# A change to a kernel

A Trainium2 kernel in Tile. Each change is traced through the code before it is run; then its result is given, and at the end why.

## The inputs

From the reference program:

~~~python
D_MODEL = 1024
BATCH = 1
SEQ = 128
DEPTH = 2
DEC_BATCH = 1
DEC_SEQ = 512
PAST_LEN = 128
GRID_W = 64
N_MIXERS = 2
N_MLA = (DEPTH + 1) // 2
N_FOURIER = DEPTH // 2
N_HEADS = 8
QK_NOPE = 128
QK_ROPE = 64
V_DIM = 128
Q_LORA = 512
KV_LORA = 256
AXIS_FREQS = QK_ROPE // 4
ROPE_THETA = 10000.0
N_FGROUPS = 4
FGROUP_DIM = D_MODEL // N_FGROUPS
D_FF = 2816
N_MOD = 9
Q_BLOCK = 128
EPS = 1e-6
ATTN_SCALE = 1.0 / math.sqrt(QK_NOPE + QK_ROPE)
kernel_name = "mla_fnet_macaron_dit_step"
_drawn_inputs = setup_inputs
def setup_inputs(seed: int = 0) -> dict:
    key = jax.random.key(seed)
    ks = jax.random.split(key, 24)
    f32 = jnp.float32
    D = D_MODEL
    nrm = lambda k, shape, s: (jax.random.normal(k, shape, f32) * s)
    return {
        "x_prompt": nrm(ks[0], (BATCH, SEQ, D), 1.0),
        "x_sample": nrm(ks[1], (DEC_BATCH, DEC_SEQ, D), 1.0),
        "cache_ckv": nrm(ks[2], (DEC_BATCH, N_MLA, PAST_LEN, KV_LORA), 1.0),
        "cache_kpe": nrm(ks[3], (DEC_BATCH, N_MLA, PAST_LEN, QK_ROPE), 1.0),
        "c": nrm(ks[4], (DEC_BATCH, D), 1.0),
        "c_ctx": nrm(ks[5], (D,), 1.0),
        "w_mod": nrm(ks[6], (DEPTH, D, N_MOD * D), 0.5 * D ** -0.5),
        "b_mod": nrm(ks[7], (DEPTH, N_MOD * D), 0.01),
        "norm_g": 1.0 + nrm(ks[8], (DEPTH, 3, D), 0.05),
        "ffn_wg": nrm(ks[9], (DEPTH, 2, D, D_FF), D ** -0.5),
        "ffn_wu": nrm(ks[10], (DEPTH, 2, D, D_FF), D ** -0.5),
        "ffn_wd": nrm(ks[11], (DEPTH, 2, D_FF, D), D_FF ** -0.5),
        "mla_w_dq": nrm(ks[12], (N_MLA, D, Q_LORA), D ** -0.5),
        "mla_q_norm": 1.0 + nrm(ks[13], (N_MLA, Q_LORA), 0.05),
        "mla_w_uq": nrm(ks[14], (N_MLA, Q_LORA, N_HEADS * (QK_NOPE + QK_ROPE)), Q_LORA ** -0.5),
        "mla_w_dkv": nrm(ks[15], (N_MLA, D, KV_LORA + QK_ROPE), D ** -0.5),
        "mla_kv_norm": 1.0 + nrm(ks[16], (N_MLA, KV_LORA), 0.05),
        "mla_w_ukv": nrm(ks[17], (N_MLA, KV_LORA, N_HEADS * (QK_NOPE + V_DIM)), KV_LORA ** -0.5),
        "mla_w_o": nrm(ks[18], (N_MLA, N_HEADS * V_DIM, D), (N_HEADS * V_DIM) ** -0.5),
        "fourier_w": nrm(ks[19], (N_FOURIER, D, D), D ** -0.5),
        "fourier_b": nrm(ks[20], (N_FOURIER, D), 0.01),
        "final_norm": 1.0 + nrm(ks[21], (D,), 0.05),
    }
def setup_inputs(seed=0):
    import zlib
    import numpy as np
    out = dict(_drawn_inputs(seed))
    spreads = {}
    factors = {'cache_ckv': 6.644, 'cache_kpe': 8.0, 'b_mod': 3.95, 'mla_q_norm': 8.0, 'fourier_b': 8.0}
    for name, (base, spread) in spreads.items():
        noise = np.random.default_rng([zlib.crc32(name.encode()), seed]).standard_normal(out[name].shape)
        drawn = base * np.exp(spread * noise) if base else spread * noise
        out[name] = __import__('jax').numpy.asarray(drawn.astype(out[name].dtype))
    for name, factor in factors.items():
        out[name] = (out[name] * factor).astype(out[name].dtype)
    return out
~~~

## The kernel

This version passes the check below. Parts that the changes do not touch are left out, as marked.

~~~python
import math
from contextlib import ExitStack
import numpy as np
import concourse.bass as bass
import concourse.tile as tile
from concourse import mybir
from concourse.masks import make_identity
from concourse._compat import with_exitstack
F32 = mybir.dt.float32
F32R = mybir.dt.float32r
I32 = mybir.dt.int32
AF = mybir.ActivationFunctionType
ALU = mybir.AluOpType
AX = mybir.AxisListType
P = 128
D = 1024
KT = D // P
NS = 512
NP = 128
NT = NS + NP
NA = 384
NB = NT - NA
NX = NA + 2
NY = NB + 2
# ... lines 25 to 29 left out
SCALE = 1.0 / math.sqrt(192.0)
UNIT = 2048
RAW = 1024
CHUNKS = (4, 4, 2, 4, 4, 4)
MAGIC = float(0x5F3759DF)
SWAP = [(i + 16) % 32 for i in range(32)]
C_BMOD = 0
C_NG = C_BMOD + 2 * NMOD * KT
C_FN = C_NG + 2 * 3 * KT
C_QN = C_FN + KT
C_KN = C_QN + 4
# ... lines 41 to 47 stand in the diff
    def feed(self, d, H):
        k = self.k
        x = k.xs(d, H)
        if d < KT - 1:
            self.acc[H] = k.add_square(self.acc[H], x, H)
        else:
            self.acc[H] = [self.acc[H], k.add_square(None, x, H)]
        t = k.half(H, F32)
        k.nc.scalar.activation(t, x, AF.Copy, scale=k.cst[:, C_FN + d : C_FN + d + 1])
        self.xg[H].append(t)
    def finish(self, H):
        self.task[H] = self.k.spawn(self.k.final(self.xg[H], self.acc[H], H))
class Units:
    def __init__(self, k):
# ... lines 62 to 74 stand in the diff
        raws = []
        for c in range(0, cols, RAW):
            e = min(RAW, cols - c)
            raw = self.k.raw()
            nc.sync.dma_start(raw[:, :e], ap[:, c : c + e])
# ... lines 80 to 85 stand in the diff
                eng.tensor_tensor(
                    lo[:, c + o : c + o + w],
                    raw[:, o : o + w],
                    hi[:, c + o : c + o + w].bitcast(F32),
                    op=ALU.subtract,
                )
        return hi, lo
    def get(self):
        if not self.ready:
            self.prefetch()
        return self.ready.pop(0).join()
# ... lines 97 to 110 left out
class Norm:
# ... lines 112 to 122 left out
    def feed(self, d, H):
        k = self.k
        if not self.started:
            self.started = True
            k.need_mod((self.l, 3 * self.i), (self.l, 3 * self.i + 1))
        self.scale(d, H)
        if H == self.carrier:
            self.extend(d)
        self.square(d, H)
    def scale(self, d, H):
        k, nc = self.k, self.k.nc
        sc = k.mod[self.l][3 * self.i + 1]
        x = k.xs(d, H)
        hi, lo = (k.tah(), k.tah()) if H == 0 else (k.tbh(), k.tbh())
        for cols, c in k.parts(H):
            s = sc[:, d, c : c + 1]
            nc.scalar.activation(hi[:, cols], x[:, cols], AF.Copy, scale=s)
            k.mark = nc.vector.scalar_tensor_tensor(
                lo[:, cols], x[:, cols], s, hi[:, cols].bitcast(F32), ALU.mult, ALU.subtract
            )
        self.h[H][d] = (hi, lo)
    def extend(self, d):
        nc = self.k.nc
        sh = self.k.mod[self.l][3 * self.i][:, d, :]
        cols = slice(NA, NX) if self.carrier == 0 else slice(NB, NY)
        hi, lo = self.h[self.carrier][d]
        nc.scalar.copy(hi[:, cols], sh)
        nc.gpsimd.tensor_tensor(lo[:, cols], sh, hi[:, cols].bitcast(F32), op=ALU.subtract)
    def square(self, d, H):
        self.acc[H] = self.k.add_square(self.acc[H], self.k.xs(d, H), H, self.adder)
    def finish(self, H):
        self.task[H] = self.k.spawn(self.k.rstd(self.acc[H], H, D, not self.columns, *self.pauses[H]))
    def later(self, H, pace=500):
        self.feeds[H] = self.k.spawn(self.feed_all(H, pace))
    def feed_all(self, H, pace):
        for d in range(KT):
            yield pace
            self.feed(d, H)
        self.finish(H)
    def get(self, H):
        if self.feeds[H] is not None:
            self.feeds[H].join()
        return self.h[H]
    def r(self, H):
        self.get(H)
        return self.task[H].join()
class Kern:
    def __init__(self, tc, ctx, io):
        self.tc = tc
        self.nc = tc.nc
        self.io = io
# ... lines 174 to 177 left out
        self.cpool = ent(tc.tile_pool(name="cst", bufs=1))
        self.apool = ent(tc.tile_pool(name="apool", bufs=40))
        self.bpool = ent(tc.tile_pool(name="bpool", bufs=46))
        self.ppool = ent(tc.tile_pool(name="ppool", bufs=3))
        self.rpool = ent(tc.tile_pool(name="rpool", bufs=3))
        self.wpool = ent(tc.tile_pool(name="wpool", bufs=3))
        self.spool = ent(tc.tile_pool(name="spool", bufs=4))
# ... lines 185 to 190 left out
    def name(self, s):
        self.n += 1
        return f"{s}_{self.n}"
    def raw(self):
        return self.rpool.tile([P, RAW], F32, tag="raw", name=self.name("raw"))
    def ta(self, dt=F32R):
        return self.tah(dt)[:, :NA]
    def tah(self, dt=F32R):
        return self.apool.tile([P, NX], dt, tag="a", name=self.name("a"))
    def tb(self, dt=F32R):
        return self.tbh(dt)[:, :NB]
    def tbh(self, dt=F32R):
        return self.bpool.tile([P, NY], dt, tag="b", name=self.name("b"))
    def half(self, H, dt=F32R):
        return self.ta(dt) if H == 0 else self.tb(dt)
    def small(self, w, dt=F32):
        return self.spool.tile([P, w], dt, tag=f"sm{w}", name=self.name("sm"))
    def bank(self):
        return self.ps1.tile([P, 512], F32, tag="t", name=self.name("t"))
    def bank2(self):
        return self.ps2.tile([P, 1024], F32, tag="s", name=self.name("s"))
    def const(self, shape, name, dt=F32):
        return self.cpool.tile(shape, dt, tag=name, name=name)
    def open_phase(self, name):
        self.phase = self.tc.tile_pool(name=self.name(name), bufs=1)
        return self.phase.__enter__()
# ... lines 217 to 223 left out
    def tick(self, ns):
        self.now += ns
        for t in list(self.tasks):
            while not t.done and t.wake <= self.now:
                t.step()
            if t.done and t in self.tasks:
                self.tasks.remove(t)
    def mm3(self, out, terms, n, first=True, last=True):
        mm = self.nc.tensor.matmul
        end = len(terms) - 1
        for i, ((wh, wl), (xh, xl)) in enumerate(terms):
            mm(out, wh, xh, start=first and i == 0, stop=False)
            mm(out, wh, xl, start=False, stop=False)
            mm(out, wl, xh, start=False, stop=last and i == end)
            if i < end:
                self.tick(3 * n / 2.35)
        self.last = 3 * n / 2.35
    def split(self, src, hi, lo, eng=None):
        self.nc.scalar.copy(hi, src)
        i = (eng or self.nc.vector).tensor_tensor(lo, src, hi.bitcast(F32), op=ALU.subtract)
        if eng is None:
            self.mark = i
        else:
            self.pmark = i
    def add_square(self, acc, src, H, eng=None):
        sq = self.half(H, F32)
        self.nc.scalar.activation(sq, src, AF.Square)
        if acc is None:
            return sq
        i = (eng or self.nc.gpsimd).tensor_tensor(acc, acc, sq, op=ALU.add)
        if eng is None:
            self.pmark = i
        return acc
    def rstd(self, acc, H, dim, bcast=True, lag=6000, gap=4200, copy=True):
        nc = self.nc
        n = NA if H == 0 else NB
        nb = n // P
        accs = acc if isinstance(acc, list) else [acc]
        yield lag
        st = self.bank()
        for j in range(nb):
            for i, a in enumerate(accs):
                nc.tensor.matmul(
                    st[:, j : j + 1],
# ... lines 268 to 273 left out
        nc.vector.tensor_scalar(v, st[:, :nb], 1.0 / dim, EPS, ALU.mult, ALU.add)
        y = self.spool.tile([P, 4], F32, tag="rstd", name=self.name("rstd"), bufs=6)[:, :nb]
# ... lines 276 to 278 left out
        yield max(0, gap - 1500)
        dgs = []
        for j in range(nb):
            dg = self.spool.tile([P, P], F32, tag="dg", name=self.name("dg"), bufs=3)
            nc.vector.tensor_scalar(dg, self.ident, y[:, j : j + 1], None, ALU.mult)
            dgs.append(dg)
        yield min(gap, 1500)
        ps = self.bank()
        for j in range(nb):
            nc.tensor.matmul(ps[:, j * P : (j + 1) * P], self.ones, dgs[j], start=True, stop=True)
        if not copy:
            return ps[:, :n]
        r = self.half(H, F32)
        nc.scalar.copy(r, ps[:, :n])
        return r
    def xs(self, d, H):
        return self.x[d][:, 0:NA] if H == 0 else self.x[d][:, NA:NT]
    def parts(self, H):
        return [(slice(0, NA), 0)] if H == 0 else [(slice(0, P), 0), (slice(P, NB), 1)]
    def mod_finish(self, l, m, ds=slice(0, KT)):
        nc = self.nc
        t = self.mod[l][m]
        o = C_BMOD + (l * NMOD + m) * KT
        b = self.cst[:, o + ds.start : o + ds.stop]
        for c in range(2):
            nc.vector.tensor_tensor(t[:, ds, c], t[:, ds, c], b, op=ALU.add)
            if m % 3 == 1:
                o = C_NG + (l * 3 + m // 3) * KT
                g = self.cst[:, o + ds.start : o + ds.stop]
# ... lines 308 to 317 stand in the diff
            if not self.modpre:
                self.modidle = self.modstop
                if self.modstop:
                    yield 0
                    continue
                self.mod_load()
            (l, m, d), raw = self.modpre.pop(0)
            self.mod_load()
            for c in range(2):
                yield paces[l, m]
                with self.tc.issue_after(self.mark.ins):
                    nc.vector.tensor_tensor_reduce(
                        self.junk,
                        raw,
                        self.crow[:, c * D : (c + 1) * D],
                        1.0,
                        0.0,
                        ALU.mult,
                        ALU.add,
                        self.mod[l][m][:, d, c : c + 1],
                    )
            if d == KT - 1:
                self.mod_finish(l, m)
                self.mod_ready.add((l, m))
    def mod_load(self):
# ... lines 343 to 345 left out
        raw = self.wmt[self.modn % 2]
        self.modn += 1
        self.nc.sync.dma_start(raw, self.io["wm"][l, m * KT + d])
        self.modpre.append(((l, m, d), raw))
# ... lines 350 to 362 left out
        if all(lm in self.mod_ready for lm in lms):
# ... lines 364 to 370 left out
    def keep_warm(self, n):
        ps = self.bank()
        for i in range(n):
            self.nc.tensor.matmul(ps[:, :P], self.ones, self.ones, start=True, stop=True)
    def mod_steps(self, m, d0, nd, tiles, pace):
        nc = self.nc
        w = nd * P // 4
        nb = w // P
        ps = self.bank()
        k = 0
        for t, nk in tiles:
            yield pace
            for i in range(nk):
                for j in range(4):
                    o = i * nd * P + j * w
# ... lines 386 to 393 left out
        row = self.ppool.tile([P, NT], F32, tag="p", name=self.name("row"))
        nc.scalar.copy(row[:, :w], ps[:, :w])
        tr = self.bank()
        for b in range(nb):
            nc.tensor.transpose(tr[:, b * P : (b + 1) * P], row[:, b * P : (b + 1) * P], self.ident)
        for b in range(nb):
            nc.vector.tensor_copy(
                self.mod[0][m][:, d0 + b : d0 + nd : nb, :],
                tr[:, b * P : (b + 1) * P].rearrange("p (j x) -> p j x", x=32)[:, :, 0:2],
            )
        self.mod_finish(0, m, slice(d0, d0 + nd))
    def add_x(self, ps, d, H, gate, nxt=None):
        for cols, c in self.parts(H):
            xd = self.xs(d, H)[:, cols]
            self.mark = self.nc.vector.scalar_tensor_tensor(
                xd, ps[:, cols], gate[:, d, c : c + 1], xd, ALU.mult, ALU.add
            )
        if nxt is not None:
            nxt.feed(d, H)
# ... lines 413 to 428 left out
    def scaled(self, ps, nrm, H):
# ... lines 430 to 432 left out
        bias = None
        if H == nrm.carrier:
            bias = self.spool.tile([P, 2, 2], F32, tag="gub", name=self.name("gub"), bufs=6)
# ... lines 436 to 445 left out
        for cols, c in self.parts(H):
# ... lines 447 to 450 left out
        hi, lo = self.half(H), self.half(H)
        self.split(g, hi, lo)
        return hi, lo
    def gate_up(self, w, nrm, H):
        ps = self.bank2()
        self.products(ps, w, nrm, H, [(k, m) for k in range(KT) for m in range(2)])
        gu, bias = self.scaled(ps, nrm, H)
        return gu, bias
    def gate_up_all(self, ws, nrm, gA, gB, free):
        c = nrm.carrier
        first = []
        for w in ws:
            gu, bias = self.gate_up(w, nrm, 0)
# ... lines 464 to 468 left out
    def gate_up_rest(self, ws, nrm, first, gA, gB, free):
        c = nrm.carrier
        for w, (guA, biasA) in zip(ws, first):
            gu, bias = self.gate_up(w, nrm, 1)
# ... lines 473 to 477 left out
    def down(self, wds, gs, H, gate, nxt=None):
        n = NA if H == 0 else NB
        for d in range(KT):
            ps = self.bank()[:, :n]
            terms = []
# ... lines 483 to 491 left out
    def ffn(self, l, i, nrm, nxt, begin=None):
        gm = (l, 2 if i == 0 else 8)
        gate = self.mod[l][gm[1]]
        u = self.units
        for ch, nf in enumerate(CHUNKS):
            last = ch == len(CHUNKS) - 1
# ... lines 498 to 500 left out
            for q in range(len(gA), nf, 2):
                if last and q == nf - 2:
                    self.mods_stop()
                ws = [u.get() for _ in range(min(2, nf - q))]
# ... lines 505 to 510 left out
    def project(self, w, base, h, H, mt, ext=False):
        n = NX if ext and H == 0 else (NA if H == 0 else NB)
        wh, wl = w
        ps = self.bank()[:, :n]
        nk = len(h)
        terms = []
# ... lines 517 to 523 left out
        ps = self.project(w, 0, nrm.get(H), H, mt, True)
# ... lines 525 to 531 left out
    def rope(self, ps, H, bias=None):
        nc = self.nc
        cos, sin = self.rtab[H]
# ... lines 535 to 543 left out
        nc.vector.tensor_tensor(a, q, cos, op=ALU.mult)
        nc.vector.tensor_tensor(sw, sw, sin, op=ALU.mult)
# ... lines 546 to 548 left out
    def mla(self, nrm, nxt):
        nc = self.nc
        u = self.units
        io = self.io
        gate = self.mod[0][5]
# ... lines 554 to 563 left out
        bias = {}
        cq = [[None] * 4, [None] * 4]
        tcq = [None, None]
        for H in range(2):
# ... lines 568 to 584 left out
        kp = [
            tuple(pool.tile([P, NA], F32R, name=f"kp{i}{H}", tag=f"kp{i}{H}") for H in range(2)) for i in range(2)
# ... lines 587 to 597 left out
        for H in range(2):
# ... lines 599 to 609 left out
        for H in range(2):
# ... lines 611 to 645 left out
        def k_nope(wu, hd):
            kk = []
            for H in range(2):
                tkv[H].join()
                ps = self.bank()[:, :NA]
                terms = []
# ... lines 652 to 660 left out
        def values(wv):
            v = []
            for t in range(6):
                H, c = (0, t * P) if t < 3 else (1, (0, 256, 128)[t - 3])
                ps = self.bank()[:, :256]
                terms = []
# ... lines 667 to 683 left out
        def softmax(sp, ncols, sc):
# ... lines 685 to 691 left out
            rs = self.small(1)
# ... lines 693 to 762 left out
        def prompt_v(st, hd, pt, ot):
            po = self.bank()[:, :P]
# ... lines 765 to 767 left out
        def oproj(ot, wo, H, nxt=None):
            for d in range(KT):
                ps = self.bank()[:, : W[H]]
                terms = []
# ... lines 772 to 793 left out
        def begin(pr):
            wu = u.get()
            S = [[None, None], [None, None]]
            begun.update(wu=wu, S=S)
            for H in range(2):
                rope_q(wu, H, S)
                yield
            q = q_nope(wu, 0, [0])
            yield
            begun["q"] = q + q_nope(wu, 0, [1])
            yield
        for pr in range(4):
            ot = [[(self.ta(), self.ta()), (self.tb(), self.tb())] for _ in range(2)]
            if pr == 0:
                wu = u.get()
                S = [[None, None], [None, None]]
# ... lines 810 to 821 left out
            else:
                wu = u.get()
                S = [[None, None], [None, None]]
# ... lines 825 to 829 left out
            st = {"S": S}
            st["q"], st["k"] = [q0, None], [k0, k1]
            p0 = [scores(st, 0, 0), scores(st, 0, 1)]
            if pr > 0:
                q1 = q_nope(wu, 1)
            else:
                k1 = k_nope(wu, 1)
                u.prefetch()
                st["v"] = values(u.get())
            st["q"][1], st["k"][1] = q1, k1
            t0 = transposed(p0)
            p1 = [scores(st, 0, 2), scores(st, 0, 3)]
            if pr > 0:
                wv = u.get()
                u.prefetch()
                st["v"] = values(wv)
            u.prefetch()
            weighted(st, 0, 0, t0, ot)
            t1 = transposed(p1)
            p2 = [scores(st, 1, 0), scores(st, 1, 1)]
            f(4 if pr else 1)
            weighted(st, 0, 1, t1, ot)
            t2 = transposed(p2)
            p3 = [scores(st, 1, 2), scores(st, 1, 3)]
            f(4 if pr else 1)
            weighted(st, 1, 0, t2, ot)
            t3 = transposed(p3)
            pp = [scores(st, 0, 4), scores(st, 1, 4)]
            f(2 if pr else 1)
            weighted(st, 1, 1, t3, ot)
            f(2 if 0 < pr < 3 else 1)
            tp = [prompt_t(p) for p in pp]
            f(2 if 0 < pr < 3 else 1)
            for hd in range(2):
                prompt_v(st, hd, tp[hd], ot)
            if pr < 3:
                f(100)
            if pr > 0:
                u.prefetch()
            wo = u.get()
            fill += [oproj(ot, wo, H, nxt if pr == 3 else None) for H in range(2)]
        f(100)
        u.prefetch(2)
        self.close_phase()
    def fourier(self, nrm, nxt):
# ... lines 875 to 912 stand in the diff
            r = rl[t]
            ps = self.bank()[:, :256]
            terms = []
            for k in range(2):
                hh, hl = nrm.get(H)[2 * g + k]
                s = slice(k * 256, (k + 1) * 256)
                terms.append(((hh[:, c : c + P], hl[:, c : c + P]), (t1[0][:, s], t1[1][:, s])))
            self.mm3(ps, terms, 256)
            y = nrm.r(H)[:, c // P : c // P + 1]
            if t < 4:
                hi, lo = self.tb(), self.tb()
# ... lines 924 to 1019 stand in the diff
        nc = self.nc
        if H == 0:
            r = yield from self.rstd(acc, H, D, True, 1300, 1600)
            for d in range(KT):
                nc.vector.tensor_tensor(xg[d], xg[d], r, op=ALU.mult)
                nc.sync.dma_start(self.io["o_y"][d][:, :NA], xg[d])
                yield 1000
            return
        r = yield from self.rstd(acc, H, D, True, 0, 0, False)
        outs = [self.raw().rearrange("p (d n) -> p d n", n=NB) for _ in range(2)]
        for d in range(KT):
            out = outs[d // 4]
            nc.vector.tensor_tensor(out[:, d % 4], xg[d], r, op=ALU.mult)
            if d % 2 == 1:
                o = self.io["o_y"][d - 1 : d + 1, :, NA:].rearrange("d p n -> p d n")
                nc.sync.dma_start(o, out[:, d % 4 - 1 : d % 4 + 1])
    def run(self):
        nc = self.nc
        io = self.io
        u = self.units
        for l in range(2):
            for i in range(2):
                if i == 1 and l == 0:
                    u.add(io["dq"][0])
                    u.add(io["dq"][1])
                    u.add(io["dkv"])
                    u.add(io["kpe"], 1024)
                    u.add(io["uq"][0])
                    u.add(io["uv"][0], 512)
                    for p in range(1, 4):
                        if p == 1:
                            u.add(io["uq"][p])
                        u.add(io["wo"][p - 1])
                        if p > 1:
                            u.add(io["uq"][p])
                        u.add(io["uv"][p], 512)
                    u.add(io["wo"][3])
# ... lines 1057 to 1065 stand in the diff
                        u.add(io["gu"][l * 2 + i, j])
                    for j in range(f // 2, (f + nf) // 2):
                        u.add(io["dn"][l * 2 + i, j])
                    f += nf
        self.cst = self.const([P, NCONST], "cst")
        nc.sync.dma_start(self.cst, io["cst"])
        self.x = []
        for d in range(KT):
            t = self.const([P, NT], f"x{d}")
            self.x.append(t)
        self.ones = self.const([P, P], "ones")
        nc.vector.memset(self.ones, 1.0)
        self.mhalf = self.const([P, 4], "mhalf")
        nc.vector.memset(self.mhalf, -0.5)
# ... lines 1080 to 1086 stand in the diff
        nc.scalar.activation(self.cond32.rearrange("p (k c) -> p k c", c=32)[:, :, 0:2], cc, AF.Silu)
        self.mod_ready = set()
        paces = {}
        for l in range(2):
            for m in range(2 if l == 0 else 0, NMOD):
                paces[l, m] = 1300 if (l, m) == (0, 2) else (3800 if l == 0 else 4300)
                for d in range(KT):
                    self.modq.append((l, m, d))
        self.modtask = Task(self, self.mods(paces))
        def mods_on():
            pool = self.open_phase("mods")
            self.crow = pool.tile([P, 2 * D], F32, name=self.name("crow"), tag="crow")
            self.junk = pool.tile([P, D], F32, name=self.name("junk"), tag="junk")
            self.wmt = [pool.tile([P, D], F32, name=self.name("wmt"), tag=f"wmt{i}") for i in range(2)]
# ... lines 1101 to 1107 left out
        def begin(nrm, gA, gB):
            spare = [self.junk, *self.wmt, self.crow[:, :D], self.crow[:, D:]]
            def tiles(src, nk, o, ahead=4):
                n = src.shape[0]
                for q in range(min(ahead, n)):
                    nc.sync.dma_start(spare[(o + q) % 5], src[q])
                def gen():
                    for q in range(n):
                        yield spare[(o + q) % 5], nk
                        if q + ahead < n:
                            nc.sync.dma_start(spare[(o + q + ahead) % 5], src[q + ahead])
                return gen()
            def load_x(ds, cols):
                for d in ds:
                    nc.sync.dma_start(self.x[d][:, cols], io["x"][d][:, cols])
            lower, upper = range(KT // 2), range(KT // 2, KT)
            A, B = slice(0, NA), slice(NA, NT)
            t = tiles(io["wm1"][0], 2, 0)
            load_x(lower, A)
            u.prefetch(2, nc.vector)
# ... lines 1128 to 1131 left out
            for d in lower:
                nrm.scale(d, 0)
            ws = [u.get()]
            ps = [self.bank2(), self.bank2()]
            self.products(ps[0], ws[0], nrm, 0, [(k, m) for m in range(2) for k in lower])
            self.tick(self.last)
            for d in range(KT):
                nrm.square(d, 0)
            ws.append(u.get())
            step = self.spawn(self.mod_steps(1, 4, 4, t, 900))
            nrm.finish(0)
            self.products(ps[1], ws[1], nrm, 0, [(k, m) for m in range(2) for k in lower])
            self.tick(self.last)
            step.join()
            for d in upper:
                nrm.scale(d, 0)
            load_x(range(KT), B)
            u.prefetch()
            first = []
            step = self.spawn(self.mod_steps(0, 0, KT, tiles(io["wm0"], 1, 3), 1200))
            for f in range(2):
                self.products(ps[f], ws[f], nrm, 0, [(k, m) for m in range(2) for k in upper])
                first.append(self.scaled(ps[f], nrm, 0))
                self.tick(self.last)
            for d in range(KT):
                nrm.scale(d, 1)
                nrm.square(d, 1)
            nrm.finish(1)
            ws.append(u.get())
            first.append(self.gate_up(ws[2], nrm, 0))
            self.tick(self.last)
# ... lines 1163 to 1167 left out
            self.gate_up_rest(ws, nrm, first, gA, gB, u.prefetch)
# ... lines 1169 to 1176 left out
        nxt = Norm(self, 0, 1)
        self.ffn(0, 0, nrm, nxt, begin)
        mods_off()
        nrm, nxt = nxt, Norm(self, 0, 2)
        nxt.pauses[0] = (7500, 5500)
        self.mla(nrm, nxt)
        mods_on()
        mods_go()
        nrm, nxt = nxt, Norm(self, 1, 0)
        self.ffn(0, 1, nrm, nxt)
        nrm, nxt = nxt, Norm(self, 1, 1)
        nxt.columns = True
        nxt.pauses = [(6000, 0), (5000, 0)]
        self.mods_start()
        self.ffn(1, 0, nrm, nxt)
        self.modtask.join()
        mods_off()
        nrm, nxt = nxt, Norm(self, 1, 2)
        nxt.adder = nc.vector
        self.fourier(nrm, nxt)
        nrm, nxt = nxt, Final(self)
        self.ffn(1, 1, nrm, nxt)
        for t in nxt.task:
            t.join()
# ... lines 1201 to 1207 stand in the diff
    cols = np.tile(np.arange(64, dtype=np.float32), NS // 64)
    inv = (1.0 / np.power(np.float32(10000.0), np.arange(16, dtype=np.float32) / np.float32(16))).astype(np.float32)
    ang = np.stack([rows[:, None] * inv, cols[:, None] * inv], axis=1).astype(np.float32).astype(f8)
    ang = ang[_TPERM]
    cos = np.ones((64, NT), f8)
    sin = np.zeros((64, NT), f8)
    for a in range(2):
        for h in range(2):
            r = slice(a * 32 + h * 16, a * 32 + h * 16 + 16)
            cos[r, :NS] = np.cos(ang[:, a, :]).T
            sin[r, :NS] = np.sin(ang[:, a, :]).T * (-1.0 if h == 0 else 1.0)
    rope = np.concatenate([np.tile(cos, (2, 1)), np.tile(sin, (2, 1))], axis=1).astype(np.float32)
    k = np.arange(256)
    c1 = np.zeros((256, 256), f8)
# ... lines 1222 to 1235 stand in the diff
    v = v.reshape(-1, P)
    return v.T
def _layout(inputs):
    i = {k: np.asarray(v) for k, v in inputs.items()}
# ... lines 1240 to 1246 stand in the diff
    cst[:, C_FN : C_FN + 8] = _ftiles(i["final_norm"])
    cst[:, C_QN : C_QN + 4] = _ftiles(i["mla_q_norm"])
    cst[:, C_KN : C_KN + 2] = _ftiles(i["mla_kv_norm"])
    cst[:, C_FB : C_FB + 8] = _ftiles(i["fourier_b"])
# ... lines 1251 to 1256 stand in the diff
    a["wm1"] = wm[0, :, D : 2 * D].reshape(KT // 2, 2, P, 2, 512).transpose(3, 0, 2, 1, 4).reshape(2, KT // 2, P, RAW)
    a["wm0"] = wm[0, :, :D].reshape(KT, P, RAW)
    a["wm"] = wm.transpose(0, 2, 1).reshape(2, NMOD * KT, P, D)
    def gu(w):
        return w.reshape(4, KT, P, NF, P).transpose(0, 3, 2, 1, 4)
    a["gu"] = np.stack([gu(i["ffn_wg"]), gu(i["ffn_wu"])], axis=3).reshape(4, NF, P, UNIT)
    a["dn"] = i["ffn_wd"].reshape(4, NF // 2, 2, P, D).transpose(0, 1, 3, 2, 4).reshape(4, NF // 2, P, UNIT)
    def kmaj(w, m):
        return w.reshape(-1, P, m, P).transpose(1, 2, 0, 3)
    dq = kmaj(i["mla_w_dq"][0], 4)
    a["dq"] = dq.reshape(P, 2, UNIT).transpose(1, 0, 2)
    wkv = i["mla_w_dkv"][0]
    a["dkv"] = kmaj(wkv[:, :256], 2).reshape(P, UNIT)
    a["kpe"] = kmaj(np.concatenate([wkv[:, 256:], wkv[:, 256:]], axis=1), 1).reshape(P, 1024)
    uq = i["mla_w_uq"][0].reshape(512, HEADS, 192)
    ukv = i["mla_w_ukv"][0].reshape(256, HEADS, 256)
    uqs, uvs = [], []
    for p in range(4):
        hp = slice(2 * p, 2 * p + 2)
        uqs.append(
            np.concatenate(
                [
                    kmaj(uq[:, hp, :P].reshape(512, 256), 2).reshape(P, 1024),
                    kmaj(uq[:, hp, P:].reshape(512, P), 1).reshape(P, 512),
                    kmaj(ukv[:, hp, :P].reshape(256, 256), 2).reshape(P, 512),
                ],
                axis=1,
            )
        )
        uvs.append(ukv[:, hp, P:].reshape(2, P, 256).transpose(1, 0, 2).reshape(P, 512))
    a["uq"] = np.stack(uqs)
    a["uv"] = np.stack(uvs)
    a["wo"] = i["mla_w_o"][0].reshape(4, 2, P, D).transpose(0, 2, 1, 3).reshape(4, P, UNIT)
    a["rope"] = rope
# ... lines 1291 to 1303 stand in the diff
    a["dftx"] = np.concatenate([dftp, d1[:, :, :P].reshape(P, 256), cos128.reshape(P, 256)], axis=1)
    return {k: np.ascontiguousarray(v) for k, v in a.items()}
_OUTS = {"o_y": (KT, P, NT), "o_ckv": (2, P, P), "o_kpe": (64, P)}
def kernel(**inputs):
    import concourse.bacc as _bacc
    from concourse.bass_utils import run_bass_kernel_spmd as _run
    nc = _bacc.Bacc("TRN2", target_bir_lowering=False, num_devices=1, dynamic_dma_scratch_size=1024)
    arrays, io = {}, {}
    for name, v in _layout(inputs).items():
        arrays[f"in_{name}"] = v
        io[name] = nc.dram_tensor(f"in_{name}", v.shape, mybir.dt.from_np(v.dtype), kind="ExternalInput").ap()
    for name, shape in _OUTS.items():
        io[name] = nc.dram_tensor(f"out_{name}", shape, F32, kind="ExternalOutput").ap()
    with tile.TileContext(nc) as tc:
        backbone(tc, io)
    r = _run(nc, [arrays], core_ids=[0]).results[0]
    y = r["out_o_y"].reshape(D, NT)
# ... lines 1321 to 1327 stand in the diff
~~~

## The check

Each version is built for the chip and then run in the instruction-level simulator with its race detector on. The run must end, and the outputs must be finite and agree with the reference within bounds. A version can fail by a data race, a semaphore race, a deadlock, NaN or inf, wrong values, a read of memory that it has not written, or a refusal by the build. The simulator fills memory that was never written with NaN and refuses most reads of bytes that still belong to an earlier tile. Tile gives a tile its slot at its first write; tiles of one tag take their slots in the order in which the code first writes them, while other ready work may be reordered; a deadlock over slots is found when the kernel is built. The race detector takes semaphore waits and drains, with what follows from them, as order. Queue order serves between TensorE's matmuls and transposes, except in the row-tile case below; on another engine it does not order a compute instruction's write after an earlier compute instruction's read, whatever the distance. It also counts as data races, when nothing orders them, two engines on one PSUM bank and 32-partition quadrant, reads included; two matmuls from different row tiles of one tiling mode into one bank and quadrant; and two Pool instructions in which different Q7 cores both read or both write the same 16 partitions, the cores being counted from each operand's start partition. A wait on an engine's compute instruction covers its earlier compute instructions. Most reads of SBUF or PSUM bytes last written under another tensor's name are refused, padding included.

## Change 1, to the kernel above

~~~diff
--- before.py
+++ after.py
@@ -41,7 +41,10 @@
 C_FB = C_KN + 2
 C_COND = C_FB + KT
 C_MASK = C_COND + 2 * KT
+C_ROW = C_MASK + 1
 NCONST = 256
+NC = 258
+NE = 324
 class Final:
     def __init__(self, k):
         self.k, self.acc, self.task, self.xg = k, [None, None], [None, None], [[], []]
@@ -62,13 +65,13 @@
         self.k = k
         self.todo = []
         self.ready = []
-    def add(self, ap, cols=UNIT):
-        self.todo.append((ap, cols))
+    def add(self, ap, cols=UNIT, fold=False):
+        self.todo.append((ap, cols, fold))
     def prefetch(self, n=1, eng=None):
         for _ in range(n):
             if self.todo:
                 self.ready.append(self.k.spawn(self.load(*self.todo.pop(0), eng or self.k.nc.gpsimd)))
-    def load(self, ap, cols, eng):
+    def load(self, ap, cols, fold, eng):
         nc = self.k.nc
         hi = self.k.wpool.tile([P, UNIT], F32R, tag="whi", name=self.k.name("whi"))
         lo = self.k.wpool.tile([P, UNIT], F32R, tag="wlo", name=self.k.name("wlo"))
@@ -80,6 +83,14 @@
             raws.append((raw, c, e))
         for i, (raw, c, e) in enumerate(raws):
             yield 1500 if i else 4000
+            if fold:
+                f = self.k.raw()
+                a, b = raw[:, : RAW // 2], raw[:, RAW // 2 :]
+                mask = self.k.cst[:, C_MASK : C_MASK + 1]
+                nc.vector.tensor_tensor(f[:, : RAW // 2], a, b, op=ALU.add)
+                nc.vector.scalar_tensor_tensor(f[:, RAW // 2 :], a, mask, b, ALU.mult, ALU.subtract)
+                raw = f
+                yield 1000
             nc.scalar.copy(hi[:, c : c + e], raw[:, :e])
             for o in range(0, e, 512):
                 w = min(512, e - o)
@@ -308,10 +319,6 @@
                 nc.vector.scalar_tensor_tensor(t[:, ds, c], t[:, ds, c], 1.0, g, ALU.add, ALU.mult)
         if m % 3 == 2 and m != 5:
             nc.vector.tensor_scalar(t, t, 0.5, None, ALU.mult)
-        if (l, m) == (1, 5):
-            fb = self.cst[:, C_FB : C_FB + KT]
-            for c in range(2):
-                nc.vector.tensor_tensor(self.cfb[:, :, c], t[:, :, c], fb, op=ALU.mult)
     def mods(self, paces):
         nc = self.nc
         while self.modpre or self.modq:
@@ -875,38 +882,45 @@
         nc = self.nc
         u = self.units
         gate = self.mod[1][5]
-        mask = self.cst[:, C_MASK : C_MASK + 1]
         t1 = u.get()
         A1 = {}
         rl = []
         pool = self.open_phase("fourier")
         z = pool.tile([P, 256], F32, name="fz", tag="fz")
         nc.vector.memset(z, 0.0)
-        fc = pool.tile([P, 6 * P], F32, name="fc", tag="fc")
+        nd = 2 * (NE - NC)
+        fc = pool.tile([P, 4 * P + nd], F32, name="fc", tag="fc")
         nc.sync.dma_start(fc, self.io["dftx"])
-        dftp = fc[:, : 2 * P]
+        dftp = fc[:, :nd]
         cps = self.bank()
         for m in range(2):
             for k in range(2):
                 nc.tensor.matmul(
                     cps[:, m * 8 : (m + 1) * 8],
-                    fc[:, (2 + 2 * m + k) * P : (3 + 2 * m + k) * P],
+                    fc[:, nd + (2 * m + k) * P : nd + (2 * m + k + 1) * P],
                     self.mod[1][3].rearrange("p (g k) c -> p k g c", k=2)[:, k],
                     start=k == 0,
                     stop=k == 1,
                 )
-        cb = [pool.tile([P, 4, 2], F32, name=f"cb{m}", tag=f"cb{m}") for m in range(2)]
-        for m in range(2):
-            for c, n in ((0, NS), (1, NP)):
-                nc.scalar.activation(
-                    cb[m][:, :, c], cps[:, c:8:2], AF.Copy, scale=math.sqrt(n)
-                )
-                if m == 1:
-                    nc.scalar.activation(cb[1][0:1, :, c], cps[0:1, 8 + c : 16 : 2], AF.Copy, scale=math.sqrt(n))
+        cb = pool.tile([P, 4, 2], F32, name="cb", tag="cb")
+        cb128 = pool.tile([P, 2], F32, name="cb128", tag="cb128")
+        nc.vector.memset(cb128, 0.0)
+        for c, n in ((0, NS), (1, NP)):
+            nc.scalar.activation(cb[:, :, c], cps[:, c:8:2], AF.Copy, scale=math.sqrt(n))
+            for g in range(4):
+                rows = slice(32 * g, 32 * g + 3)
+                o = 8 + 2 * g + c
+                nc.scalar.activation(cb128[rows, c : c + 1], cps[rows, o : o + 1], AF.Copy, scale=math.sqrt(n))
         for t in range(5):
             r = pool.tile([P, 256], F32R if t < 4 else F32, name=f"rl{t}", tag=f"rl{t}")
             nc.vector.tensor_copy(r, z)
             rl.append(r)
+        w128 = pool.tile([P, D], F32, name="w128", tag="w128")
+        nc.sync.dma_start(w128, self.io["fw128"])
+        whi = pool.tile([P, D], F32R, name="w128hi", tag="w128hi")
+        w128c = pool.tile([P, D], F32R, name="w128c", tag="w128c")
+        nc.scalar.copy(whi, w128)
+        nc.vector.scalar_tensor_tensor(w128c, whi.bitcast(F32), self.cst[:, C_ROW + 1 : C_ROW + 2], w128, ALU.mult, ALU.add)
         late = []
         for t, g in [(t, g) for g in range(4) for t in range(3)] + [(t, g) for g in range(4) for t in (3, 4)]:
             H, c = (0, t * P) if t < 3 else (1, (t - 3) * P)
@@ -924,96 +938,85 @@
                 nc.scalar.activation(hi, ps, AF.Copy, scale=y)
                 self.mark = nc.vector.scalar_tensor_tensor(lo, ps, y, hi.bitcast(F32), ALU.mult, ALU.subtract)
                 A1[t, g] = (hi, lo)
-                late.append((r[:, 32 * g : 32 * g + 1], hi[:, P : P + 1].bitcast(F32)))
-                late.append((r[:, P + 32 * g : P + 32 * g + 1], lo[:, P : P + 1].bitcast(F32)))
+                late.append((r[:, 32 * g : 32 * g + 3], hi[:, P : P + 1].bitcast(F32).to_broadcast([P, 3])))
+                late.append((r[:, P + 32 * g : P + 32 * g + 3], lo[:, P : P + 1].bitcast(F32).to_broadcast([P, 3])))
             else:
                 a = self.tb(F32)
                 nc.scalar.activation(a, ps, AF.Copy, scale=y)
                 A1[t, g] = a
-                late.append((r[:, 32 * g : 32 * g + 1], a[:, P : P + 1]))
+                late.append((r[:, 32 * g : 32 * g + 3], a[:, P : P + 1].to_broadcast([P, 3])))
             self.tick(self.last)
             while len(late) > (4 if (t, g) != (4, 3) else 0):
                 nc.scalar.copy(*late.pop(0))
         u.prefetch()
         ct = u.get()
         st = u.get()
-        NC = 258
-        def tab(w, t, n):
-            return w[0][:, t * n : (t + 1) * n], w[1][:, t * n : (t + 1) * n]
-        def pq(g):
-            pp = self.bank()
-            self.mm3(pp[:, :NC], [(tuple(a[:, :P] for a in A1[t, g]), tab(ct, t, NC)) for t in range(4)], NC)
+        def tab(w, t):
+            return w[0][:, t * NC : (t + 1) * NC], w[1][:, t * NC : (t + 1) * NC]
+        def token_dft(terms, prompt, w, dft):
+            ps = self.bank()
+            self.mm3(ps[:, :NC], [(x, tab(w, t)) for t, x in enumerate(terms)], NC)
             self.tick(self.last)
-            pq = self.bank()
-            self.mm3(pq[:, :256], [(tuple(a[:, P:] for a in A1[t, g]), tab(st, t, 256)) for t in range(4)], 256)
+            nc.tensor.matmul(ps[:, NC:NE], prompt, dft, start=True, stop=True)
+            return ps[:, :NE]
+        def both(ps):
+            hi, lo = self.ta(), self.ta()
+            self.split(ps, hi[:, :NE], lo[:, :NE])
+            return hi[:, :NE], lo[:, :NE]
+        dcos, dsin = dftp[:, : NE - NC], dftp[:, NE - NC :]
+        pr = token_dft([(rl[t][:, :P], rl[t][:, P:]) for t in range(4)], rl[4][:, :P], ct, dcos)
+        rs = self.ppool.tile([P, NT], F32, tag="p", name=self.name("rs"))
+        nc.vector.tensor_tensor(pr[:, 255:322:66], pr[:, 255:322:66], cb128, op=ALU.add)
+        nc.scalar.copy(rs[:, :NE], pr)
+        rhi = self.ta()
+        nc.scalar.copy(rhi[:, :NE], rs[:, :NE])
+        edge = self.ta()[:, :NE]
+        nc.vector.scalar_tensor_tensor(
+            edge, rhi[:, :NE].bitcast(F32), self.cst[:, C_ROW : C_ROW + 1], rs[:, :NE], ALU.mult, ALU.add
+        )
+        even, odd = [], []
+        for g in range(4):
+            pp = token_dft([tuple(a[:, :P] for a in A1[t, g]) for t in range(4)], A1[4, g][:, :P], ct, dcos)
+            nc.vector.tensor_tensor(pp[:, 255:322:66], pp[:, 255:322:66], cb[:, g, :], op=ALU.add)
+            even.append(both(pp))
+            qq = token_dft([tuple(a[:, P:] for a in A1[t, g]) for t in range(4)], A1[4, g][:, P:], st, dsin)
+            odd.append(both(qq))
+        u.prefetch(2)
+        def out(w, d):
+            ps = self.bank2()
+            o = (d % 2) * RAW
+            terms = [[], []]
+            for i, parts in enumerate((even, odd)):
+                for g in range(4):
+                    s = slice(o + (4 * i + g) * P, o + (4 * i + g + 1) * P)
+                    terms[i].append(((w[0][:, s], w[1][:, s]), parts[g]))
+            self.mm3(ps[:, :NE], terms[0], NE, last=False)
+            nc.tensor.matmul(ps[:, :NE], w128c[:, d * P : (d + 1) * P], edge, start=False, stop=True)
             self.tick(self.last)
-            po = self.bank()
-            nc.tensor.matmul(po[:, :P], A1[4, g][:, :P], dftp[:, :P], start=True, stop=True)
-            nc.tensor.matmul(po[:, P:256], A1[4, g][:, P:], dftp[:, P:], start=True, stop=True)
-            return pp, pq, po
-        pr = self.bank()
-        self.mm3(pr[:, :NC], [((rl[t][:, :P], rl[t][:, P:]), tab(ct, t, NC)) for t in range(4)], NC)
-        nc.tensor.matmul(pr[:, 384:512], rl[4][:, :P], dftp[:, :P], start=True, stop=True)
-        rs = self.ppool.tile([P, NT], F32, tag="p", name=self.name("rs"))
-        nc.scalar.copy(rs[:, 0:257], pr[:, 0:257])
-        nc.scalar.copy(rs[:, 257:512], pr[:, 1:256])
-        nc.scalar.copy(rs[:, 512:640], pr[:, 384:512])
-        qms = []
-        for i in range(2):
-            q = pool.tile([P, 260], F32, name=f"qm{i}", tag=f"qm{i}")
-            nc.vector.memset(q[:, 256:257], 0.0)
-            qms.append(q)
-        y = {}
-        for g in range(4):
-            pp, pqs, po = pq(g)
-            qm = qms[g % 2]
-            nc.scalar.activation(qm[:, :256], pqs[:, :256], AF.Copy, scale=mask)
-            qp = self.tb(F32)
-            nc.scalar.activation(qp[:, :P], po[:, P:256], AF.Copy, scale=mask)
-            for s, op, inv in ((0, ALU.subtract, ALU.add), (1, ALU.add, ALU.subtract)):
-                if s == 0:
-                    yt = pool.tile([P, NT], F32, tag="y", name=self.name("y"), bufs=3)
-                else:
-                    yt = self.ppool.tile([P, NT], F32, tag="p", name=self.name("y"))
-                nc.vector.tensor_tensor(yt[:, 0:257], pp[:, 0:257], qm[:, 0:257], op=op)
-                nc.vector.tensor_tensor(yt[:, 257:512], pp[:, 1:256], qm[:, 1:256], op=inv)
-                nc.vector.tensor_tensor(yt[:, 512:640], po[:, :P], qp[:, :P], op=op)
-                if s == 1:
-                    nc.scalar.copy(yt[0:1, :], rs[32 * g : 32 * g + 1, :])
-                nc.vector.tensor_tensor(yt[:, 0:513:512], yt[:, 0:513:512], cb[s][:, g, :], op=ALU.add)
-                hs2 = []
-                for H in range(2):
-                    hi, lo = self.half(H), self.half(H)
-                    self.split(yt[:, :NA] if H == 0 else yt[:, NA:], hi, lo, None if H == 0 else nc.gpsimd)
-                    hs2.append((hi, lo))
-                y[2 * g + s] = hs2
-        u.prefetch(2)
-        def out(w, q, H):
-            n = NA if H == 0 else NB
+            e = self.ta(F32)[:, :NE]
+            nc.scalar.activation(e, ps[:, :NE], AF.Identity, bias=self.cst[:, C_FB + d : C_FB + d + 1])
+            self.mm3(ps[:, 512 : 512 + NE], terms[1], NE)
+            minus, plus = self.ta(F32)[:, :NE], self.ta(F32)[:, :NE]
+            nc.vector.tensor_tensor(minus, e, ps[:, 512 : 512 + NE], op=ALU.subtract)
+            nc.vector.tensor_tensor(plus, e, ps[:, 512 : 512 + NE], op=ALU.add)
+            x = self.x[d]
+            for xc, src, c in (
+                (slice(0, 257), plus[:, :257], 0),
+                (slice(257, NS), minus[:, :255], 0),
+                (slice(NS, NS + 65), plus[:, NC : NC + 65], 1),
+                (slice(NS + 65, NT), minus[:, NC : NC + 63], 1),
+            ):
+                self.mark = nc.vector.scalar_tensor_tensor(
+                    x[:, xc], src, gate[:, d, c : c + 1], x[:, xc], ALU.mult, ALU.add
+                )
+            nxt.feed(d, 0)
+            self.tick(self.last)
+        for q in range(4):
+            w = u.get()
             for j in range(2):
-                with self.tc.issue_after(self.mark.ins):
-                    for cols, c in self.parts(H):
-                        xd = self.xs(2 * q + j, H)[:, cols]
-                        nc.vector.tensor_scalar(xd, xd, self.cfb[:, 2 * q + j, c : c + 1], None, ALU.add)
-                ps = self.bank()[:, :n]
-                terms = []
-                for k in range(KT):
-                    s = slice((j * KT + k) * P, (j * KT + k + 1) * P)
-                    terms.append(((w[0][:, s], w[1][:, s]), y[k][H]))
-                self.mm3(ps, terms, n)
-                self.add_x(ps, 2 * q + j, H, gate, nxt if H == 0 else None)
-                self.tick(self.last)
-        ws = [u.get()]
-        out(ws[0], 0, 0)
-        out(ws[0], 0, 1)
-        u.prefetch()
-        for q in range(1, 4):
-            ws.append(u.get())
-            out(ws[q], q, 0)
+                out(w, 2 * q + j)
+            u.prefetch()
         nxt.finish(0)
-        for q in range(1, 4):
-            out(ws[q], q, 1)
-            u.prefetch()
         nxt.later(1)
         self.close_phase()
     def final(self, xg, acc, H):
@@ -1057,9 +1060,9 @@
                 elif i == 1:
                     u.add(io["dft1"], 512)
                     u.add(io["dftc"], 4 * 258)
-                    u.add(io["dfts"], 1024)
+                    u.add(io["dfts"], 4 * NC)
                     for q in range(4):
-                        u.add(io["fw"][q])
+                        u.add(io["fw"][q], fold=True)
                 f = 0
                 for nf in CHUNKS:
                     for j in range(f, f + nf):
@@ -1080,7 +1083,6 @@
         self.ident = self.const([P, P], "ident")
         make_identity(nc, self.ident)
         self.mod = [[self.const([P, KT, 2], f"mod{l}_{m}") for m in range(NMOD)] for l in range(2)]
-        self.cfb = self.const([P, KT, 2], "cfb")
         self.cond32 = self.tb(F32)
         nc.vector.memset(self.cond32, 0.0)
         cc = self.cst[:, C_COND : C_COND + 2 * KT].rearrange("p (k c) -> p k c", c=2)
@@ -1201,7 +1203,8 @@
 @with_exitstack
 def backbone(ctx, tc, io):
     Kern(tc, ctx, io).run()
-_TPERM = np.concatenate([np.arange(0, 257), np.arange(511, 256, -1)])
+_TPERM = np.concatenate([np.arange(1, 256), [0, 256], np.arange(511, 256, -1)])
+_PPERM = np.concatenate([np.arange(1, 64), [0, 64], np.arange(127, 64, -1)])
 def _tables():
     f8 = np.float64
     rows = np.repeat(np.arange(NS // 64, dtype=np.float32), 64)
@@ -1222,14 +1225,14 @@
     c1[:, 0:129] = np.cos(2 * np.pi * ((k[:, None] * np.arange(129)) % 256) / 256) / 16
     c1[:, 129:256] = np.sin(2 * np.pi * ((k[:, None] * np.arange(1, 128)) % 256) / 256) / 16
     dft1 = c1.reshape(2, P, 256).transpose(1, 0, 2).reshape(P, 512)
-    t = _TPERM
-    ct = np.cos(2 * np.pi * ((t[:, None] * np.arange(258)) % 512) / 512) / math.sqrt(512)
-    st = np.sin(2 * np.pi * ((t[:, None] * np.arange(256)) % 512) / 512) / math.sqrt(512)
-    dftc = ct.reshape(4, P, 258).transpose(1, 0, 2).reshape(P, 4 * 258)
-    dfts = st.reshape(4, P, 256).transpose(1, 0, 2).reshape(P, 1024)
-    tp = np.arange(P)
-    ap = 2 * np.pi * ((tp[:, None] * tp) % P) / P
-    dftp = np.concatenate([np.cos(ap), np.sin(ap)], axis=1) / math.sqrt(P)
+    def dft(perm, n):
+        h = n // 2
+        ang = 2 * np.pi * ((perm[:, None] * perm[: h + 1]) % n) / n
+        c, s = np.zeros((n, h + 2), f8), np.zeros((n, h + 2), f8)
+        c[:, : h + 1], s[:, : h - 1] = np.cos(ang), np.sin(ang)[:, : h - 1]
+        return c / math.sqrt(n), s / math.sqrt(n)
+    dftc, dfts = (x.reshape(4, P, NC).transpose(1, 0, 2).reshape(P, 4 * NC) for x in dft(_TPERM, NS))
+    dftp = np.concatenate(dft(_PPERM, NP), axis=1)
     f4 = np.float32
     return rope, dft1.astype(f4), dftc.astype(f4), dfts.astype(f4), dftp.astype(f4)
 def _ftiles(v):
@@ -1240,7 +1243,7 @@
     rope, dft1, dftc, dfts, dftp = _tables()
     a = {}
     xs = i["x_sample"][0].T[:, _TPERM]
-    a["x"] = np.concatenate([xs, i["x_prompt"][0].T], axis=1).reshape(KT, P, NT)
+    a["x"] = np.concatenate([xs, i["x_prompt"][0].T[:, _PPERM]], axis=1).reshape(KT, P, NT)
     cst = np.zeros((P, NCONST), np.float32)
     cst[:, C_BMOD : C_BMOD + 144] = _ftiles(i["b_mod"])
     cst[:, C_NG : C_NG + 48] = _ftiles(i["norm_g"])
@@ -1251,6 +1254,8 @@
     cst[:, C_COND : C_COND + 16 : 2] = _ftiles(i["c"])
     cst[:, C_COND + 1 : C_COND + 16 : 2] = _ftiles(i["c_ctx"])
     cst[1:, C_MASK] = 1.0
+    cst[1::32, C_ROW] = -1.0
+    cst[2::32, C_ROW + 1] = -1.0
     a["cst"] = cst
     a["crow"] = np.concatenate([i["c"].reshape(-1), i["c_ctx"].reshape(-1)])
     wm = i["w_mod"]
@@ -1291,13 +1296,15 @@
     a["cckv"] = i["cache_ckv"][0, 0].T.reshape(2, P, P).transpose(1, 0, 2).reshape(P, 256)
     kpe = i["cache_kpe"][0, 0].T
     a["ckpe"] = np.concatenate([kpe, kpe], axis=0)
-    rows = np.zeros((KT, P), np.int64)
+    fw = i["fourier_w"][0].reshape(4, 256, KT, P)
+    pair = np.zeros((2, 4, P, KT, P), np.float32)
+    pair[0] = fw[:, :P]
+    pair[1, :, 1:] = fw[:, :P:-1]
+    a["fw"] = pair.transpose(2, 3, 0, 1, 4).reshape(P, 4, UNIT).transpose(1, 0, 2)
+    edge = np.zeros((P, D), np.float32)
     for g in range(4):
-        rows[2 * g] = 256 * g + np.arange(P)
-        rows[2 * g + 1] = 256 * g + (256 - np.arange(P))
-        rows[2 * g + 1, 0] = 256 * g + P
-    fw = i["fourier_w"][0][rows.reshape(-1)]
-    a["fw"] = kmaj(fw, 8).reshape(P, 4, UNIT).transpose(1, 0, 2)
+        edge[32 * g : 32 * g + 3] = i["fourier_w"][0][256 * g + P]
+    a["fw128"] = edge
     a["dft1"], a["dftc"], a["dfts"] = dft1, dftc, dfts
     d1 = dft1.reshape(P, 2, 256)
     cos128 = np.repeat(d1[:, :, P : P + 1], P, axis=2)
@@ -1321,7 +1328,11 @@
     ys = np.zeros((NS, D), np.float32)
     ys[_TPERM] = y[:, :NS].T
     y_sample = ys[None]
-    y_prompt = np.ascontiguousarray(y[:, NS:].T)[None]
-    new_ckv = np.ascontiguousarray(r["out_o_ckv"].reshape(256, P).T)[None, None]
-    new_kpe = np.ascontiguousarray(r["out_o_kpe"].T)[None, None]
+    def prompt(v):
+        out = np.zeros((NP, v.shape[0]), np.float32)
+        out[_PPERM] = v.T
+        return out[None]
+    y_prompt = prompt(y[:, NS:])
+    new_ckv = prompt(r["out_o_ckv"].reshape(256, P))[None]
+    new_kpe = prompt(r["out_o_kpe"])[None]
     return y_prompt, y_sample, new_ckv, new_kpe
~~~

### Trace

1. The hunks, in order.
 - Constants: `C_ROW = C_MASK + 1`, `NC`, `NE = 324`; `cst` gains columns `C_ROW` and `C_ROW + 1`.
 - `Units.add/prefetch/load`: a `fold` flag. A folding load takes extra tiles `f` of tag `raw` (`rpool`, `bufs=3`).
 - `mod_finish`: the `cfb` products go; the bias is now applied in `out` from `C_FB`.
 - `fourier` setup: `fc` resized, `cb` single, `cb128`, three `w128` tiles, broadcast `late` copies.
 - `fourier` body: `token_dft`, `even`/`odd`, `edge`, a new `out` on a `bank2` tile, `ta` tiles.
 - `run`: `dfts` of 4*258 columns, `fw` with `fold=True`; `cfb` removed.
 - Host: `_TPERM`, `_PPERM`, tables, `fw` as pairs, `fw128`, outputs unpermuted.

2. Constants. `C_MASK` is 144+48+8+4+2+8+16 = 230, so `C_ROW` is 231 and 232, inside `NCONST = 256`. The host writes both before `a["cst"]`. Closed.

3. Space. In bytes per partition:
 - constants: 1024 (`cst`) + 20480 (`x`) + 512 + 512 + 16 + 1152 = 23696;
 - `apool` 40*1544 = 61760; `bpool` 46*1032 = 47472; `ppool` 7680; `rpool` 12288; `wpool` 6*8192 = 49152; `spool` about 1.8 KiB.

 That is about 203.8 kB. The new phase holds 1024 + 2576 + 40 + 5120 + 12288 = 21048, against 19040 before. The sum is near 224.9 kB, below 229376 less the 1024 of scratch that `kernel` asks for. Some tiles lie in unprinted lines and padding is not counted, so the total is not fully formed here, but the printed part fits.

4. `fc`: `nd = 2*66 = 132`, width 512+132 = 644. The host concatenates `dftp` (132), 256 and 256, which is 644. `fc[:, nd + (2*m+k)*P ...]` ends at 644. Closed.

5. `cb128`: memset over all partitions, then rows 32g to 32g+2 for each c. Row starts are 0, 32, 64, 96. Every byte is written before `tensor_tensor(pr[:, 255:322:66], ..., cb128)`. Index 255 is sample frequency 0 and 321 = 258+63 is prompt frequency 0. One PSUM input and one SBUF input, which the Trainium skill's PSUM page allows. Closed.

6. `token_dft`: the three-product group fills columns 0 to 257 and ends; then `ps[:, NC:NE]` starts with `start=True` in the same bank. The PSUM page says this clears bits, not data, and the earlier group is complete. Closed.

7. `edge`: row 0 gives rounded `rs`, row 1 gives `rs - rhi`, row 2 rounded `rs`; `w128c` has high weights in rows 0 and 1, and `w128 - whi` in row 2. These are the three products. Other rows have zero weight and finite data. In `out`, `ps[:, :NE]` stays in the first bank and 512 to 835 in the second, so the `e` read does not share a bank with the second group. Closed.

8. `ta` tiles in `out`: `even`/`odd` hold 16, `edge` 1, `nxt.h[0]` up to 16, then `acc`, `sq`, `e`, `minus`, `plus`: 38 of 40. Earlier users end before. Closed.

9. The `raw` tag. Can a folding load find its slots? Alone: its two DMAs write A0 and A1 (slots 0, 1), `f` of chunk 0 takes slot 2, and the fold reads A0. The second `f` takes A0's slot. One load alone completes.

10. Two loads together. `u.prefetch(2)` stands after the `even`/`odd` loop, when `dft1`, `dftc` and `dfts` have already been taken from `todo` by `t1`, `ct`, `st`. So both entries are `fw` units, fold on both. Each `load` issues its DMAs before its first yield:
 `raw = self.k.raw()` / `nc.sync.dma_start(raw[:, :e], ...)`, twice, then `yield 4000`.
 The body of `spawn` is left out. The 4000 pause stands for the latency of DMAs started at the prefetch, which fits a spawn that runs to the first yield. With that, the first writes of tag `raw` come in this order: A0, A1, B0, B1, and then fA0 ahead of fA1, fB0 and fB1.

11. Slots, three in all: A0 in 0, A1 in 1, B0 in 2. B1 needs a release. Of those three, A0's only readers are the fold instructions that write fA0: `nc.vector.tensor_tensor(f[:, : RAW // 2], a, b, op=ALU.add)` and the next line. fA0 is first written after B1 in code order, so it can get no slot before B1 has one. A1 is read only by the fold writing fA1, and B0 by that writing fB0, both later still. B1 waits for A0, A0's release waits for fA0, and fA0 waits behind B1: a cycle.

12. Does the passing version have the same four writes? It does, but there A0 was read by `nc.scalar.copy(hi..., raw...)` and the subtract, which write `whi`/`wlo`, not tag `raw`. B1 then simply waited. Only the fold's output in the same tag closes the cycle. Could an earlier prefetch have shifted the pair? Even if `fw[0]` was already loading, the pair becomes two later `fw` units, with the same four leading writes.

13. Sign of the odd part, in case the build ends. The old code made `pp - qm` for tokens 0 to 256 with weight row k, and `pp + qm` with row 256-k: E(a+b) - Q(a-b). The new fold's second half is `a*mask - b`, i.e. a-b, and the sine tables keep a positive sign. Yet `(slice(0, 257), plus[:, :257], 0)` adds Q(a-b), and `minus` goes to the mirrored tokens. Columns 0 to 254 are frequencies 1 to 255, so the sine part enters with the opposite sign. That would be wrong values in both sequences if the kernel ran.

14. Host side: `pair[1, :, 1:] = fw[:, :P:-1]` takes rows 255 to 129, 127 of them; the chunk layout per d is [pair, g, P], matching `o + (4*i+g)*P`. `prompt` unpermutes `y`, `ckv` and `kpe`. Closed apart from step 13.

15. Weighing. The slot cycle of step 11 is met when the kernel is built, before any value exists; it rests on the unprinted `spawn` starting a load at once. The sign of step 13 would only show after a run. The forecast is a deadlock over the `raw` slots, with wrong values as the alternative.

Verdict before the run: it deadlocks (chance of passing: 3 in 100).

### Result

The version deadlocked.

~~~text
DeadlockException: Deadlock detected!
Tile raw_2820_19258 (needed by I-19259, InstDMACopy from kernel.py::82) is waiting for a slot of tag 'raw' of pool 'rpool' (bufs=3); all of that tag's slots are held by raw_2815_19250, raw_2816_19252, raw_2819_19256.
If the tiles on a line above must be live at the same time, raise bufs= for their tag or give some of them another tag.
  line 1324, in kernel: with tile.TileContext(nc) as tc:
~~~

## Trying a fix

Step 11 found the deadlock: raw_2820, the DMA of kernel.py::82, is B1. Holders raw_2815 and raw_2816 fit A0 and A1, and raw_2819 fits B0; those fold reads wait on later raw tiles. Here the fold's extra tile `f` is moved out of that tag. Step 13's swapped signs would surface next.

~~~diff
--- before.py
+++ after.py
@@ -85,10 +85,10 @@
             yield 1500 if i else 4000
             if fold:
-                f = self.k.raw()
+                f = self.k.ppool.tile([P, NT], F32, tag="p", name=self.k.name("fold"))
                 a, b = raw[:, : RAW // 2], raw[:, RAW // 2 :]
                 mask = self.k.cst[:, C_MASK : C_MASK + 1]
                 nc.vector.tensor_tensor(f[:, : RAW // 2], a, b, op=ALU.add)
-                nc.vector.scalar_tensor_tensor(f[:, RAW // 2 :], a, mask, b, ALU.mult, ALU.subtract)
-                raw = f
+                nc.vector.scalar_tensor_tensor(b, a, mask, b, ALU.mult, ALU.subtract)
+                nc.scalar.copy(a, f[:, : RAW // 2])
                 yield 1000
             nc.scalar.copy(hi[:, c : c + e], raw[:, :e])
@@ -1002,8 +1002,8 @@
             x = self.x[d]
             for xc, src, c in (
-                (slice(0, 257), plus[:, :257], 0),
-                (slice(257, NS), minus[:, :255], 0),
-                (slice(NS, NS + 65), plus[:, NC : NC + 65], 1),
-                (slice(NS + 65, NT), minus[:, NC : NC + 63], 1),
+                (slice(0, 257), minus[:, :257], 0),
+                (slice(257, NS), plus[:, :255], 0),
+                (slice(NS, NS + 65), minus[:, NC : NC + 65], 1),
+                (slice(NS + 65, NT), plus[:, NC : NC + 63], 1),
             ):
                 self.mark = nc.vector.scalar_tensor_tensor(
~~~

The fold now rewrites its own raw tile, and its half-width sum rests in a p tile of 640 columns, whose readers need no further slot. So A0 can be released before B1, and no space is added. Frequencies 1 to 255 receive E minus Q, as before the change, and their mirrors E plus Q. The remaining risks are unprinted p users, the unformed SBUF total and any other fault that the build error hid. Chance of passing: 80 in 100.

The patched version passed the check.

The run confirms that the two hunks together build and pass; the patched version was not run on a chip. It cures the slot deadlock and keeps the fold. It gives up a separate output tile: each folded chunk takes one more `nc.scalar.copy`, into `a`, and shares the `p` slots with `rs`. A tag of its own for `f` would be another place to mend; by step 3's sum there is no room left for a full tile of 4096 bytes. The sign swap was not run alone.

## Why change 1 failed

The check states the rule that decides the case: tiles of one tag get their slots in the order of first write. A tile whose release depends on a write that stands behind a waiting tile of its own tag can never free its slot for that tile. Before the change, the readers of a raw tile wrote `whi` and `wlo`, so the fourth DMA merely waited.

The second fault is one of sign, read from the code and not shown alone by a run. The real part of the transform is the cosine product less the sine product. With positive sine tables and the fold's a-b, the odd part is subtracted at frequencies 1 to 255 and added at their mirrors. The prompt follows the same rule, with 1 to 63.

On a chip. The build stops while the instructions are being ordered, so no program exists and nothing reaches a chip.

The trace in hindsight. Steps 10 and 11 decided it, and step 12's comparison with the passing code holds. Step 10 rested on the left-out body of `spawn`; the message, with a DMA waiting for `raw`, supports the eager start.

Step 13's second fault was never run in the failing version. The patched version swaps `plus` and `minus` in those four lines and passes within the bounds, which supports the reading together with the old code. Step 3's space sum, left open in the trace, is settled: the patched version adds no pool space, and it builds.

To carry over. When a staged load gains an intermediate tile, check whether it shares the tag of its own input. If it does, count the tiles of that tag that are first written before it, by all loads in flight, and whose release waits for it or for a later tile of the tag: they must be fewer than `bufs`.
